# A change to a kernel

A Trainium2 kernel in raw Bass. Each change is traced through the code before it is run; then its result is given, and at the end why.

## The inputs

From the reference program:

~~~python
D_MODEL = 1024
BATCH = 1
SEQ = 256
DEPTH = 2
BLOCK = 128
EPS = 1e-6
NEG = -1e30
MLA_HEADS = 8
MLA_Q_RANK = 256
MLA_KV_RANK = 128
MLA_NOPE = 64
MLA_ROPE = 32
MLA_V = 64
MLA_WIDTH = MLA_HEADS * MLA_V
ROPE_THETA = 10000.0
SWA_HEADS = 8
SWA_KV_HEADS = 2
SWA_GROUP = SWA_HEADS // SWA_KV_HEADS
SWA_HEAD_DIM = 64
SWA_WINDOW = 128
SWA_WIDTH = SWA_HEADS * SWA_HEAD_DIM
SWA_KV_WIDTH = SWA_KV_HEADS * SWA_HEAD_DIM
DIFF_HEADS = 4
DIFF_HEAD_DIM = 64
DIFF_WIDTH = DIFF_HEADS * 2 * DIFF_HEAD_DIM
REL_BUCKETS = 32
REL_MAX_DIST = 128
REL_HEADS = SWA_HEADS + DIFF_HEADS
N_BRANCH = 3
IN_SPLITS = (MLA_Q_RANK, MLA_KV_RANK, MLA_ROPE, MLA_WIDTH,
             SWA_WIDTH, SWA_KV_WIDTH, SWA_KV_WIDTH, SWA_WIDTH,
             DIFF_WIDTH, DIFF_WIDTH, DIFF_WIDTH, DIFF_WIDTH,
             N_BRANCH * D_MODEL)
IN_COLS = sum(IN_SPLITS)
N_EVEN = (DEPTH + 1) // 2
N_ODD = DEPTH // 2
LRU_WIDTH = D_MODEL // 2
LRU_BLOCKS = 8
LRU_BLOCK = LRU_WIDTH // LRU_BLOCKS
TOP_K = 2
def setup_inputs(seed=0):
    out = dict(first_inputs(seed))
    for name, value in second_inputs(seed + 1).items():
        if name != "x":
            out[name + "_2"] = value
    return out
def setup_inputs(seed=0):
    import zlib
    import numpy as np
    out = dict(_drawn_inputs(seed))
    spreads = {}
    factors = {'g_q': 4.65,
     'sink': 8.0,
     'norm_mix_2': 2.936,
     'norm_ffn_2': 2.77,
     'norm_final_2': 8.11,
     'ev_ga_b_2': 8.0,
     'ev_gx_b_2': 8.0,
     'ev_f_b_2': 15.131,
     'od_gate_b_2': 5.156,
     'od_head_norm_2': 4.667}
    for name, (base, spread) in spreads.items():
        noise = np.random.default_rng([zlib.crc32(name.encode()), seed]).standard_normal(out[name].shape)
        drawn = base * np.exp(spread * noise) if base else spread * noise
        out[name] = __import__('jax').numpy.asarray(drawn.astype(out[name].dtype))
    for name, factor in factors.items():
        out[name] = (out[name] * factor).astype(out[name].dtype)
    return out
~~~

## The kernel

This version passes the check below. Parts that the changes do not touch are left out, as marked.

~~~python
from contextlib import ExitStack
import numpy as np
import concourse.bass as bass
from concourse import mybir
F32 = mybir.dt.float32
F32R = mybir.dt.float32r
I32 = mybir.dt.int32
U32 = mybir.dt.uint32
ALU = mybir.AluOpType
ACT = mybir.ActivationFunctionType
AX_X = mybir.AxisListType.X
P = 128
EPS = 1e-6
NEG = -1e30
HEAD = 64
ROPE = 32
def lam_init(layer):
    return 0.8 - 0.6 * float(np.exp(-0.3 * layer))
def shape_constants(S):
# ... lines 20 to 28 left out
    inv = np.float32(10000.0) ** (-np.arange(0, ROPE, 2, dtype=np.float32) / np.float32(ROPE))
# ... lines 30 to 32 left out
    for j in range(P):
        if j % ROPE < ROPE // 2:
            rot[j + ROPE // 2, j] = -1.0
        else:
            rot[j - ROPE // 2, j] = 1.0
# ... lines 38 to 47 left out
    before = (j < i)
# ... lines 49 to 53 left out
class Ticks:
    def __init__(self, known):
        self.known, self.counts = known, {}
    def tick(self, sem, *step, by=1):
        self.counts[sem.name] = self.counts.get(sem.name, 0) + by
        self.counts[(sem.name, *step)] = self.counts[sem.name]
        return by
    def when(self, sem, *step):
        return self.known.get((sem.name, *step), 1)
def two_blocks(nc, A, C, out, known):
    _, S, D = A["x"].shape
# ... lines 65 to 70 left out
    tick, when = ticks.tick, ticks.when
# ... lines 72 to 82 left out
    def sem(name):
        return ctx.enter_context(nc.semaphore(name))
# ... lines 85 to 146 left out
    before, iota = mean[256], mean[128]
    flat = place(3 * KD * S)
    gates = split(flat, 24, S)
    lines = flat[:, 0:512]
    onehot_sb, window_sb = flat[0:32, 5248:5760], None
    table = place(12, 384)
# ... lines 153 to 156 left out
    krope = place(S)
    qn, qr, kn = place(4, S), place(2, S), place(4, S)
    va = place(NT, 512)
    o = {"a": z["a"], "b": z["b"], "c": kn}
# ... lines 161 to 170 left out
    def q_full(i):
        return qn[:, i] if i < 4 else qr[:, i - 4] if i < 6 else gates[:, 12 + i]
    def k_full(i):
        return kn[:, i] if i < 4 else gates[:, 16 + i]
# ... lines 175 to 258 left out
    lines_out, table_in = sem("lines_out"), sem("table_in")
    slot_loaded = [sem(f"slot_loaded{i}") for i in range(RING)]
    consts_set, rows_ready = sem("consts_set"), sem("rows_ready")
    psum_ready = sem("psum_ready")
    act_step, dve_step, ada_step = sem("act_step"), sem("dve_step"), sem("ada_step")
    weighted_step = sem("weighted_step")
    x_ready, h_ready, sq_ready, rstd_ready = sem("x_ready"), sem("h_ready"), sem("sq_ready"), sem("rstd_ready")
    upper_ready, lower_ready = sem("upper_ready"), sem("lower_ready")
    h_upper_ready, h_split = sem("h_upper_ready"), sem("h_split")
    left_hi_ready, left_ready = sem("left_hi_ready"), sem("left_ready")
    piece_hi_ready, piece_ready = sem("piece_hi_ready"), sem("piece_ready")
    lame_ready, root_ready = sem("lame_ready"), sem("root_ready")
# ... lines 271 to 277 stand in the diff
    stat_ready, probT_ready, o_ready = sem("stat_ready"), sem("probT_ready"), sem("o_ready")
    oc_ready, y_ready, yo_ready = sem("oc_ready"), sem("y_ready"), sem("yo_ready")
    lru_act, lru_dve, lru_pool = sem("lru_act"), sem("lru_dve"), sem("lru_pool")
    flog_spread, clog_sum, clog_rows = sem("flog_spread"), sem("clog_sum"), sem("clog_rows")
    clog_ready, hidden_ready, silu_ready = sem("clog_ready"), sem("hidden_ready"), sem("silu_ready")
    gla_act, gla_dve, gstate_ready = sem("gla_act"), sem("gla_dve"), sem("gstate_ready")
    gscore_ready, go_ready = sem("gscore_ready"), sem("go_ready")
    route_ready, route_act = sem("route_ready"), sem("route_act")
    tok_ready, loaded_norm = sem("tok_ready"), sem("loaded_norm")
    pos_ready = sem("pos_ready")
    item_products, item_scalar, item_vector = sem("item_products"), sem("item_scalar"), sem("item_vector")
    expert_loaded = [sem(f"expert_loaded{i}") for i in range(ERING)]
# ... lines 290 to 319 left out
    for l in range(L):
# ... lines 321 to 328 left out
        for key, a, b in edges:
            if key in ("qb", "zb"):
                for i in range(2):
                    src = cols("w_in", l, a, b)
                    item((key + "1" * i, l), None, (KD, 256), lambda tile: [
                        (tile[:, :, P * j + HEAD * g:P * j + HEAD * g + HEAD],
                         src[:, :, HEAD * (4 * g + 2 * i + j):HEAD * (4 * g + 2 * i + j) + HEAD])
# ... lines 336 to 338 left out
            elif key == "ckv":
                src = cols("w_in", l, a, b)
                item((key, l), None, (KD, 256), lambda tile: [(tile[:, :, 0:P], src[:, :, 0:P])] + [
                    (tile[:, :, P + ROPE * j:P + ROPE * j + ROPE], src[:, :, P:P + ROPE]) for j in range(4)])
            else:
                item((key, l), cols("w_in", l, a, b))
            if key == "qb":
                uq = cols("w_uq", l, 0, 768).rearrange("p k (h d) -> p k h d", d=HEAD + ROPE)
                item(("uq", l), None, (2, 768), lambda tile: [
                    (tile[:, k, a_:b_].rearrange("p (h d) -> p h d", h=8), uq[:, k, :, c_:d_])
                    for k in range(2) for a_, b_, c_, d_ in ((0, 512, 0, HEAD), (512, 768, HEAD, HEAD + ROPE))])
                ukv = A["w_ukv"][l].rearrange("p (h d) -> p h d", d=2 * HEAD)
                item(("ukv", l), None, (2, 512), lambda tile: [
                    (tile[:, j].rearrange("p (h d) -> p h d", h=8), ukv[:, :, HEAD * j:HEAD * j + HEAD])
# ... lines 353 to 360 left out
        for b, name in (("a", "w_o_mla"), ("b", "w_o_swa"), ("c", "w_o_diff")):
            for i in range(2):
                if b == "b":
                    rows_ = A[name][l].rearrange("(g k d) n -> g d k n", g=2, d=HEAD)[:, :, :, 512 * i:512 * i + 512]
                    item(("wo" + b, l, i), None, (4, 512), lambda tile: [
                        (tile[HEAD * g:HEAD * g + HEAD], rows_[g]) for g in range(2)])
# ... lines 367 to 426 left out
    def psum(eng, *key):
        eng.wait_ge(psum_ready, when(psum_ready, *key))
        return bank[known.get(("bank", *key), 0)]
# ... lines 430 to 444 left out
    SCALE = {"a": float(HEAD + ROPE) ** -0.5, "b": HEAD ** -0.5, "c": HEAD ** -0.5, "f": HEAD ** -0.5}
    def value_cols(b, i):
        if b == "c":
            return 128, i // 2, 0
        return (HEAD, i // 2, HEAD * (i % 2)) if b == "a" else (HEAD, i % 4, HEAD * (i // 4))
# ... lines 450 to 464 left out
    def after(q):
        steps = [("y", 0)] * (q == 1)
        for n in range(NBLK):
            if q == nth[3, n, 1] + 2:
                steps += [("add", 0)] * (n == 0) + [("hid", n)] + [("gateT", 0)] * (n == 1) + [("pick", 0)] * (n == 2)
            if n + 1 < NBLK and q == nth[1, n + 1, 1] + 2:
                steps += [("hT", n)]
        if q == NH - 1:
            steps += [("xe", 0), ("hT", NBLK - 1), ("xe", 1)]
        return steps
    def span(sem):
# ... lines 476 to 483 stand in the diff
        order = {"gemm": [0, 1, 2, 3], "attn": [4, 5, 6, 7], "acc": [4, 5, 6, 7]}
        turn = {"gemm": 0, "attn": 0}
        busy = {}
        def claim(group, key, freed_by, *step):
            n = order[group][turn[group] % 4]
            turn[group] += 1
            if n in busy:
                pe.wait_ge(busy[n][0], busy[n][1])
            busy[n] = (freed_by, when(freed_by, *step))
            ticks.counts[("bank", *key)] = n
            return bank[n]
# ... lines 495 to 500 left out
        def chunk(key, group, freed_by, step, K, left, right, cols=S, rows=P, base=0, fresh=None):
            b = claim(group, key, freed_by, *step)
            for k in range(K):
                if fresh:
                    pe.wait_ge(h_ready, when(h_ready, *fresh, k))
                m = nc.tensor.matmul(b[base:base + rows, 0:cols], left(k), right(k), start=(k == 0), stop=(k == K - 1))
            m.then_inc(psum_ready, wrote(*key))
            return b
# ... lines 509 to 525 left out
        def spread(key, first, n, freed_by, *step):
            pe.wait_ge(rstd_ready, when(rstd_ready, *key))
            b = claim("gemm", ("r", *key, first), freed_by, *step)
            for t in range(n):
                m = nc.tensor.matmul(b[:, P * t:P * t + P], rtok[:, first + t:first + t + 1].broadcast_to([P, P]), ident,
# ... lines 531 to 565 left out
                        upper_used[first[tile] + j] = ticks.counts["psum_ready"]
# ... lines 567 to 612 left out
        pe.wait_ge(ident_in, when(ident_in, "all"))
# ... lines 614 to 620 left out
        pe.wait_ge(loaded_rows, when(loaded_rows, "all"))
        b = claim("gemm", ("vecs",), vecs_ready, "all")
# ... lines 623 to 629 left out
        for a in range(2):
            w = take("ada", 0, 2 * ADA_MATMUL + a)
            for j in range(2):
                for k in range(KD):
                    m = nc.tensor.matmul(b[:, 2 * a + j:2 * a + j + 1], w[:, k, P * j:P * j + P],
                                         c_act[:, k:k + 1], start=(k == 0), stop=(k == KD - 1))
        m.then_inc(psum_ready, wrote("mod", 0, ADA_MATMUL))
        for a in range(2):
            release("ada", 0, 2 * ADA_MATMUL + a)
        def scores(u):
            br, l, i, _ = u
# ... lines 641 to 646 stand in the diff
                pe.wait_ge(kb_cleared, when(kb_cleared, l))
            else:
                pe.wait_ge(kc_halves, when(kc_halves, l))
            for t in range(NT):
                s = b[:, S * t:S * t + S]
                tok = slice(P * t, P * t + P)
                if br == "a":
                    m = nc.tensor.matmul(s, q_full(i)[0:HEAD + ROPE, tok], k_full(i)[0:HEAD + ROPE], start=True, stop=True)
                elif br == "b":
                    m = nc.tensor.matmul(s, qb[:, i % 4, tok], kb_half(i // 4), start=True, stop=True)
                else:
# ... lines 658 to 685 left out
        def run_units(us, between, behind):
            for n in range(len(us) + 2):
                if n < len(us):
                    scores(us[n])
                    between(n)
                else:
                    behind(n - len(us))
                if 0 < n <= len(us) and us[n - 1][3]:
                    turn_probs(us[n - 1])
                if n > 1 and us[n - 2][3]:
                    values(us[n - 2])
        wo_slot = {}
        def branch_out(br, l, c):
# ... lines 699 to 703 left out
            chunk(("wo" + br, l, c), "gemm", y_ready, (br, l, c), 4,
# ... lines 705 to 707 left out
        def modulation(l, i):
            b = claim("gemm", ("mod", l, i), modsum_ready, l, i)
            sums = ada_sum(l, i)
            pe.wait_ge(ada_ready, when(ada_ready, l, i))
            for a in range(2):
                for j in range(2):
                    m = nc.tensor.matmul(b[:, 2 * a + j:2 * a + j + 1], sums[:, a, P * j:P * j + P], ones_sb[:, 0:1],
                                         start=True, stop=True)
            m.then_inc(psum_ready, wrote("mod", l, i))
        for l in range(L):
            if l == 0:
                for i in range(3):
                    modulation(0, i)
# ... lines 721 to 726 left out
            if l == 0:
                pe.wait_ge(loaded_bias, when(loaded_bias, "all"))
                b = claim("gemm", ("lines",), const_ready, "lines")
                nc.tensor.matmul(b[0:12, :], rel_bias_sb, onehot_sb, start=True, stop=True)\
                    .then_inc(psum_ready, wrote("lines"))
            project((("ckv", l, 0), proj_ready, (("ckv", l), 0)))
            project((("kr", l), proj_ready, (("ckv", l), 1)))
            if l == 0:
# ... lines 735 to 737 left out
                nc.tensor.matmul(b[:, 0:2 * L], ones_sb[0:HEAD, 0:P], lamp[0:HEAD, :], start=True, stop=True)\
# ... lines 739 to 748 left out
            pe.wait_ge(loaded_tables, when(loaded_tables, "all"))
            chunk(("rotk", l), "gemm", rope_ready, ("k", l), 1, lambda k: rot, lambda k: krope)
            w = take("uq", l)
            pe.wait_ge(cn_ready, when(cn_ready, "q", l, 1))
            for m_ in range(4):
                chunk(("qn", l, m_), "gemm", proj_ready, ("qn", l, m_), 2,
                      lambda k: w[:, k, P * m_:P * m_ + P], lambda k: cq[:, k])
            for m_ in range(2):
                chunk(("qr", l, m_), "gemm", proj_ready, ("qr", l, m_), 2,
                      lambda k: w[:, k, 512 + P * m_:512 + P * m_ + P], lambda k: cq[:, k])
            release("uq", l)
            for m_ in range(2):
                pe.wait_ge(proj_ready, when(proj_ready, "qr", l, m_))
                chunk(("rotq", l, m_), "gemm", rope_ready, ("q", l, 4 * m_ + 3), 1, lambda k: rot, lambda k: qrope[:, m_])
# ... lines 763 to 769 stand in the diff
                nc.tensor.matmul(b, cq[:, 2, P * t:P * t + P], w[:, 1], start=True, stop=True)\
                    .then_inc(psum_ready, wrote("va", l, t))
            release("ukv", l)
            project((("kb", l, 0), proj_ready, (("kvb", l), 0)))
            project((("vbt", l), proj_ready, (("kvb", l), 1)))
            for name in ("zb", "qc", "kc", "vc", "zc"):
                for j in range(2):
                    if name == "vc":
                        project_tokens(("vc" + "1" * j, l), ("vc", l, j), proj_ready)
                        continue
                    for n in range(2):
                        project(((name, l, 2 * j + n), z_ready if name[0] == "z" else proj_ready,
# ... lines 782 to 788 left out
                if l == 0 and name in ("zb", "qc", "kc"):
                    modulation(*{"zb": (0, 4), "qc": (0, 5), "kc": (1, 0)}[name])
            def gate_share(n):
                project((("gcols", l, n), tanh_ready, (("gcols", l, n // 2), n % 2)))
                if (l, n) in SLOW_SUMS:
                    modulation(*SLOW_SUMS[l, n])
# ... lines 795 to 800 left out
            if l == 0:
                modulation(1, 1)
# ... lines 803 to 831 left out
        pe.wait_ge(flog_spread, when(flog_spread, "all"))
        chunk(("flog",), "gemm", clog_ready, ("flog",), KD, lambda k: flogw[:, k], lambda k: h[:, k],
# ... lines 834 to 841 left out
        pe.wait_ge(loaded_block2, when(loaded_block2, "all"))
        for g in range(2):
            for c in range(4):
                if g == 0:
                    pe.wait_ge(lru_dve, when(lru_dve, "conv", c))
                chunk(("lru", g, c), "gemm", lru_act, ("gate", g, c), 1, lambda k: lru_w[:, g, c], lambda k: xc[:, c])
# ... lines 848 to 863 left out
        def fox_values(i):
            c, row = i // 2, HEAD * (i % 2)
            if row == 0:
                fox_out[0] = claim("gemm", ("o", "f", c), left_ready, "mixed", 4 + c)
            b = fox_out[0][row:row + HEAD]
# ... lines 869 to 871 left out
            v = [vf[:, t, HEAD * i:HEAD * i + HEAD] for t in range(NT)]
# ... lines 873 to 889 left out
        pe.wait_ge(clog_rows, when(clog_rows, "all"))
# ... lines 891 to 952 left out
        chunk(("lr",), "gemm", proj_ready, ("lr",), KD, lambda k: w[:, k], lambda k: h[:, k], rows=16, fresh=("mix", 1))
        release("lr")
        for name in ("gq", "gk"):
            for c in range(4):
                project_piece((name + "1" * (c // 2),), c % 2, (name, c), proj_ready,
                              fresh=("mix", 1) if (name, c) == ("gq", 0) else None)
                if (name, c) == ("gq", 0):
                    pe.wait_ge(proj_ready, when(proj_ready, "lr"))
                    pe.wait_ge(loaded_gla, when(loaded_gla, "all"))
                    for d in range(4):
                        chunk(("glog", d), "gemm", gla_act, ("glog", d), 1, lambda k: w2lr[0:16, P * d:P * d + P],
# ... lines 964 to 1069 left out
        pe.wait_ge(loaded_moe, when(loaded_moe, "all"))
        pe.wait_ge(route_ready, when(route_ready, "chosen"))
        b = claim("gemm", ("pos",), pos_ready, "all")
# ... lines 1073 to 1101 left out
        m.then_inc(item_products, tick(item_products, by=max(span(item_products), 1)))
# ... lines 1103 to 1175 left out
    def _(act):
        def fetch(s, dst, src, **how):
            act.dma_start(dst, src, **how).then_inc(s, tick(s, by=16))
# ... lines 1179 to 1181 left out
        ticks.counts[("loaded_rows", "all")] = ticks.counts["loaded_rows"]
        act.wait_ge(consts_set, when(consts_set, "eps"))
        act.wait_ge(vecs_ready, when(vecs_ready, "all"))
        nc.scalar.activation(c_t, vec("c", 0, 8), ACT.Tanh, scale=0.5).then_inc(act_step, tick(act_step, "c"))
        def modulation(l, i):
            b = psum(act, "mod", l, i)
            if l > 0:
                act.wait_ge(mod_ready, when(mod_ready, "mod", l - 1))
            nc.scalar.activation(modsum[:, 4 * i:4 * i + 4], b[:, 0:4], ACT.Copy)\
                .then_inc(modsum_ready, tick(modsum_ready, l, i))
# ... lines 1192 to 1204 left out
        def piece_upper(n):
# ... lines 1206 to 1212 left out
            nc.scalar.activation(piece_tiles(n, *src.shape[1:])[0], src, ACT.Copy)\
                .then_inc(piece_hi_ready, tick(piece_hi_ready, n))
        def form_upper(n):
# ... lines 1216 to 1221 left out
            nc.scalar.activation(split(upper[:, n % PIECES], KD, P), upper_source(n)[0], ACT.Copy)\
# ... lines 1223 to 1225 left out
        def left_upper(key, k, src, *ready):
            act.wait_ge(*ready)
            nc.scalar.activation(left_hi[:, k], src, ACT.Copy).then_inc(left_hi_ready, tick(left_hi_ready, *key, k))
        def pair_uppers(key):
            for c in range(0, KD, 2):
                act.wait_ge(h_ready, when(h_ready, *key, c + 1))
                nc.scalar.activation(left_hi[:, c:c + 2], h[:, c:c + 2], ACT.Copy)\
# ... lines 1233 to 1241 left out
        def copy_out(key, dst, n=S):
            b = psum(act, *key)
            nc.scalar.activation(dst, b[0:dst.shape[0], 0:n], ACT.Copy).then_inc(proj_ready, tick(proj_ready, *key))
# ... lines 1245 to 1261 left out
        def turned_out(u):
# ... lines 1263 to 1267 left out
            nc.scalar.activation(probsT[:, n % 2].rearrange("p a b -> p (a b)"), b, ACT.Copy)\
                .then_inc(probT_ready, tick(probT_ready, br, l, i))
        def squared_out(u):
            br, l, i, _ = u
            if br == "c":
# ... lines 1273 to 1275 left out
                nc.scalar.activation(o["c"][:, i // 2], b[:, 0:S], ACT.Copy)\
                    .then_inc(oc_ready, tick(oc_ready, "sq", l, i // 2))
        def run_units(us, between):
            for n in range(len(us) + 2):
                if n < len(us):
                    exps(us[n])
                    between(n)
                if 0 < n <= len(us) and us[n - 1][3]:
                    turned_out(us[n - 1])
                if n > 1 and us[n - 2][3]:
                    squared_out(us[n - 2])
        def gate_share(l, n):
            half_tanh(("gcols", l, n), gates[:, n])
            if n < 20:
                form_behind(("gcols", l, n // 2), n % 2)
            if (l, n) in SLOW_SUMS:
                modulation(*SLOW_SUMS[l, n])
        for l in range(L):
# ... lines 1294 to 1303 left out
            if l == 0:
# ... lines 1305 to 1307 left out
                for n, name in enumerate(("lam_q1", "lam_k1", "lam_q2", "lam_k2")):
                    fetch(loaded_bias, lamv[0:HEAD, n], A[name].rearrange("l d -> d l"),
                          allow_slow_non_contiguous=True)
                ticks.counts[("loaded_bias", "all")] = ticks.counts["loaded_bias"]
# ... lines 1312 to 1319 left out
                ticks.counts[("loaded_tables", "all")] = ticks.counts["loaded_tables"]
                modulation(0, ADA_MATMUL)
                for i in range(2):
                    modulation(0, i)
                for n in range(2):
                    form_upper(n)
                modulation(0, 2)
                for c in range(0, KD, 2):
                    act.wait_ge(h_ready, when(h_ready, "pre", l, c + 1))
                    nc.scalar.activation(h_hi(c, 2), h[:, c:c + 2], ACT.Copy)\
                        .then_inc(h_upper_ready, two(h_upper_ready, "pre", l, c))
                for n in range(2, PIECES):
                    form_upper(n)
            for c, key in enumerate((("cq", l, 0), ("cq", l, 1), ("ckv", l, 0))):
                b = psum(act, *key)
                name = ("q", l, c) if c < 2 else ("kv", l, 0)
                nc.scalar.activation(sq[:, c], b[:, 0:S], ACT.Square).then_inc(sq_ready, tick(sq_ready, *name))
                copy_out(key, cq[:, c])
                form_behind((key[0], l), key[2])
            copy_out(("kr", l), krope)
# ... lines 1340 to 1348 stand in the diff
                half_tanh(("za", l, c), z["a"][:, c])
                form_behind(("za" + "1" * (c // 2), l), c % 2)
            root("q", l, slot=1)
            root("kv", l, slot=2)
            for c in range(4):
                copy_out(("qb", l, c), qb[:, c])
            def two_heads(name, c, dst):
                b = psum(act, name, l, c)
                nc.scalar.activation(dst(2 * c)[0:HEAD], b[0:HEAD, 0:S], ACT.Copy)
                nc.scalar.activation(dst(2 * c + 1)[0:HEAD], b[HEAD:P, 0:S], ACT.Copy)\
                    .then_inc(proj_ready, tick(proj_ready, name, l, c))
            for c in range(4):
                two_heads("qn", c, q_full)
            form_behind(("qb", l), 0)
# ... lines 1363 to 1377 stand in the diff
            nc.scalar.activation(kb_half(0)[0:HEAD], b[0:HEAD, 0:S], ACT.Copy)
            nc.scalar.activation(kb_half(1)[HEAD:P], b[HEAD:P, 0:S], ACT.Copy)\
                .then_inc(proj_ready, tick(proj_ready, "kb", l, 0))
            form_behind(("kvb", l), 0)
            copy_out(("vbt", l), vbt)
            form_behind(("kvb", l), 1)
            for c in range(4):
                half_tanh(("zb", l, c), z["b"][:, c])
                form_behind(("zb" + "1" * (c // 2), l), c % 2)
                if c == 1:
# ... lines 1388 to 1396 stand in the diff
            for c in range(4):
                copy_out(("qc", l, c), qc[:, c])
                form_behind(("qc" + "1" * (c // 2), l), c % 2)
            if l == 0:
                modulation(0, 5)
            for c in range(4):
                copy_out(("kc", l, c), kc[:, c])
                form_behind(("kc" + "1" * (c // 2), l), c % 2)
            if l == 0:
                modulation(1, 0)
            for j in range(2):
                b = psum(act, "vc", l, j)
                nc.scalar.activation(vc[:, :, 256 * j:256 * j + 256], b.rearrange("p (t n) -> p t n", t=NT), ACT.Copy)\
# ... lines 1410 to 1415 stand in the diff
            run_units(units(l), lambda n: gate_share(l, n))
            if l == 0:
                modulation(1, 1)
            token_root("sub", l, n=8)
            for n in range(PIECES):
                form_upper(first["out", l, 0] + n)
            for c in range(KD):
                act.wait_ge(y_ready, when(y_ready, "sum", l, c))
                nc.scalar.activation(h_hi(c), h[:, c], ACT.Copy).then_inc(h_upper_ready, tick(h_upper_ready, "y", l, c))
            act.wait_ge(mod_ready, when(mod_ready, "gpost", l))
            for c in range(KD):
# ... lines 1427 to 1429 left out
                nc.scalar.activation(yo[:, c], b[:, 0:S], ACT.Copy, scale=gpost[:, c:c + 1])\
# ... lines 1431 to 1449 left out
        for g, name in enumerate(("ev_ga_w_2", "ev_gx_w_2")):
            for half in range(2):
                r = slice(HEAD * half, HEAD * half + HEAD)
                fetch(loaded_block2, lru_w[r, g, :, r], A[name][0].rearrange("(c a) i j -> a i c j", a=2)[half])
        ticks.counts[("loaded_block2", "all")] = ticks.counts["loaded_block2"]
        def rows_out(name, c, dst):
            b = psum(act, name, c)
            nc.scalar.activation(dst[0:HEAD, 0, c], b[0:HEAD, 0:S], ACT.Copy)
            nc.scalar.activation(dst[HEAD:P, 1, c], b[HEAD:P, 0:S], ACT.Copy)\
# ... lines 1459 to 1503 left out
        def fox_turned(i):
# ... lines 1505 to 1507 left out
            nc.scalar.activation(probsT[:, i % 2].rearrange("p a b -> p (a b)")[:, 0:3 * P], b[:, 0:3 * P], ACT.Copy)\
# ... lines 1509 to 1512 left out
        def fox_v(j):
            b = psum(act, "vf", j)
            nc.scalar.activation(vf[:, :, 256 * j:256 * j + 256], b.rearrange("p (t n) -> p t n", t=NT), ACT.Copy)\
# ... lines 1516 to 1553 left out
        ticks.counts[("loaded_gla", "all")] = ticks.counts["loaded_gla"]
# ... lines 1555 to 1559 left out
        def values_out(j):
            b = psum(act, "gv", j)
            nc.scalar.activation(gv[:, :, 256 * j:256 * j + 256], b.rearrange("p (t n) -> p t n", t=NT), ACT.Copy)\
# ... lines 1563 to 1594 left out
        def keys_out(p):
            b = psum(act, "kst", p)
            nc.scalar.activation(kstate_t[:, 2 * p:2 * p + 2].rearrange("p a b c -> p (a b c)"), b, ACT.Copy)\
# ... lines 1598 to 1601 left out
        def head_out(hd):
            b = psum(act, "go", hd)
            m = nc.scalar.activation(sq[:, 2 * hd:2 * hd + 2].rearrange("p a b -> p (a b)"), b, ACT.Square)
            for e in range(2):
                by = tick(sq_ready, "gla", hd, e)
            m.then_inc(sq_ready, 2)
            nc.scalar.activation(go[:, 2 * hd:2 * hd + 2].rearrange("p a b -> p (a b)"), b, ACT.Copy)\
# ... lines 1609 to 1630 left out
        ticks.counts[("loaded_moe", "all")] = ticks.counts["loaded_moe"]
        b = psum(act, "logits")
        nc.scalar.activation(logit_rows, b[0:NE, 0:S], ACT.Copy).then_inc(route_act, tick(route_act, "logits"))
        act.wait_ge(route_ready, when(route_ready, "diff"))
        nc.scalar.activation(route[:, 8:10, 1:2], route[:, 8:10, 0:1], ACT.Exp).then_inc(route_act, tick(route_act, "exp"))
        for name, dst in (("h", h_tok), ("x", acc)):
            for t in range(NT):
                for g in range(2):
                    b = psum(act, name + "tok", t, g)
                    nc.scalar.activation(dst[:, t, 512 * g:512 * g + 512], b, ACT.Copy)\
                        .then_inc(tok_ready, tick(tok_ready, name, t, g))
        GB = (7, 2)
        nc.scalar.activation(slot_gate, eps, ACT.Copy, scale=0.0)\
            .then_inc(item_scalar, tick(item_scalar, by=max(span(item_scalar), 1)))
# ... lines 1645 to 1647 left out
        def copy_results(sem, wait, *step):
            act.wait_ge(*wait)
            for n in range(2):
                nc.scalar.activation(y_hi[:, 512 * n:512 * n + 512], bank[4 + n], ACT.Copy, scale=slot_gate)\
                    .then_inc(sem, tick(sem, *step, n))
        with act.Fori(0, count) as i:
            for q, (w, blk, half) in enumerate(halves):
# ... lines 1655 to 1657 left out
                nc.scalar.activation(w_hi[q % 3], ring_slot(q), ACT.Copy)\
                    .then_inc(item_scalar, tick(item_scalar, "hi", q))
                for step, n in after(q):
# ... lines 1661 to 1667 left out
                    elif step == "hT":
                        act.wait_ge(item_products, at(item_products, i, "turned", n))
                        nc.scalar.activation(hT_hi.rearrange("p a b -> p (a b)"), bank[6], ACT.Copy)\
                            .then_inc(item_scalar, tick(item_scalar, "hT", n))
                    elif step == "gateT":
                        act.wait_ge(item_products, at(item_products, i, "gateT"))
                        nc.scalar.activation(gate_sink, bank[7][:, 0:S], ACT.Copy, accum_out=slot_gate)\
                            .then_inc(item_scalar, tick(item_scalar, "gateT"))
                    elif step == "xe":
                        act.wait_ge(item_products, at(item_products, i, "gather", n))
                        nc.scalar.activation(xe_hi[:, 4 * n:4 * n + 4].rearrange("p a b -> p (a b)"), bank[GB[n]],
                                             ACT.Copy).then_inc(item_scalar, tick(item_scalar, "xe", n))
# ... lines 1680 to 1689 left out
    def _(dve):
        V = nc.vector
# ... lines 1692 to 1728 left out
        def modulation(l, i):
            for k in range(KD):
                modulation_step(l, i, k)
# ... lines 1732 to 1737 left out
        V.tensor_copy(vecs[:, 0:NA + NB], b[:, 0:NA + NB]).then_inc(vecs_ready, tick(vecs_ready, "all"))
        dve.wait_ge(act_step, when(act_step, "c"))
        dve.wait_ge(vecs_ready, when(vecs_ready, "all"))
# ... lines 1741 to 1743 left out
        modulation(0, 0)
        def bias_lines():
            dve.wait_ge(loaded_bias, when(loaded_bias, "all"))
            for l in range(L):
                for j in range(2):
                    V.tensor_tensor(lamp[0:HEAD, 2 * l + j:2 * l + j + 1], lamv[0:HEAD, 2 * j, l:l + 1],
                                    lamv[0:HEAD, 2 * j + 1, l:l + 1], ALU.mult)\
                        .then_inc(const_ready, tick(const_ready, "lamp"))
            b = psum(dve, "lines")
            V.tensor_tensor(lines[0:12, :], b[0:12, :], window_sb, ALU.add)\
                .then_inc(const_ready, tick(const_ready, "lines"))
# ... lines 1755 to 1772 left out
        def twice(r):
            return r.unsqueeze(1).broadcast_to([P, 2, S])
# ... lines 1775 to 1793 left out
        def stats(u):
# ... lines 1795 to 1798 left out
            if br != "a":
                if l == 0:
                    dve.wait_ge(table_in, when(table_in, "all"))
                for t in range(NT):
                    bias = table[:, i if br == "b" else 8 + i // 2, P * (1 - t):P * (1 - t) + S]
# ... lines 1804 to 1812 left out
        def normalise(u):
            br, l, i, last = u
            n = unit_no[br, l, i]
            dve.wait_ge(exp_ready, when(exp_ready, "exp", br, l, i))
            d = den[:, n % 4]
            if br == "b":
                link(V.tensor_tensor(d, d, esink[:, n % 4], ALU.add))
            link(V.reciprocal(rden[:, n % 4], d))
            p, r = probs[:, n % 4], rden[:, n % 4]
            if br == "c" and last:
                link(V.tensor_scalar(scl[:, n % 4], r, nlam[:, l:l + 1], None, ALU.mult))
                for t in range(NT):
                    m = V.scalar_tensor_tensor(p[:, t], p[:, t], scl[:, n % 4, t:t + 1], probs[:, (n - 1) % 4, t],
                                               ALU.mult, ALU.add)
            else:
                for t in range(NT):
                    m = V.tensor_scalar(p[:, t], p[:, t], r[:, t:t + 1], None, ALU.mult)
            if last:
                m.then_inc(prob_ready, tick(prob_ready, br, l, i))
            else:
                link(m)
        def output(u):
            br, l, i, _ = u
            if br == "c":
                return
            width, c, row = value_cols(br, i)
            b = psum(dve, "o", br, l, i)
            r = slice(row, row + width)
            V.scalar_tensor_tensor(o[br][r, c], b[r, 0:S], 0.5, z[br][r, c], ALU.mult, ALU.mult)\
# ... lines 1842 to 1851 stand in the diff
                    modulation_step(*step)
                if n > 1 and us[n - 2][3]:
                    output(us[n - 2])
        def decay_rates():
            dve.wait_ge(lru_act, when(lru_act, "lam"))
            link(V.tensor_scalar(lru_s, lru_p, 2.0, None, ALU.add))
            link(V.reciprocal(lru_s, lru_s))
            link(V.tensor_tensor(lru_s, lru_s, lru_p, ALU.mult))
            link(V.tensor_tensor(lru_p, lru_s, lru_s, ALU.mult))
            link(V.memset(nsp, 1.0 / 17.0))
            for n in range(15, 0, -2):
                link(V.tensor_tensor(nsp, nsp, lru_p, ALU.mult))
# ... lines 1864 to 1886 left out
        for l in range(L):
            if l == 0:
# ... lines 1889 to 1892 left out
                modulation(l, 1)
                modulation(l, 2)
# ... lines 1895 to 1905 left out
                dve.wait_ge(loaded_tables, when(loaded_tables, "all"))
# ... lines 1907 to 1926 left out
                lower((("qb" + "1" * (c // 2), l), c % 2))
            if l == 0:
                V.scalar_tensor_tensor(lru_p, vec("ev_lambda_2", 0, 4), -1.0, vec("ev_lambda_2", 0, 4), ALU.mult, ALU.max)\
                    .then_inc(lru_dve, tick(lru_dve, "lam_abs"))
                V.tensor_scalar(halfb[:, 0:4], vec("ev_ga_b_2", 0, 4), 0.5, None, ALU.mult)
                V.tensor_scalar(halfb[:, 4:8], vec("ev_gx_b_2", 0, 4), 0.5, None, ALU.mult)
            r = inverse_root("q", l, slot=1)
            dve.wait_ge(proj_ready, when(proj_ready, "ckv", l, 0))
            for c in range(2):
                V.scalar_tensor_tensor(cq[:, c], cq[:, c], vec("g_q", 2 * l + c), r, ALU.mult, ALU.mult)\
                    .then_inc(cn_ready, tick(cn_ready, "q", l, c))
# ... lines 1938 to 1943 stand in the diff
                link(V.tensor_tensor(dst, dst, cos, ALU.mult))
                V.tensor_tensor(dst, dst, tmp[:, 0], ALU.add).then_inc(rope_ready, tick(rope_ready, *name))
                dve.wait_ge(rope_ready, when(rope_ready, *name))
            rotate(("rotk", l), krope, "k", l)
            if l == 0:
                lambdas()
            lower((("kvb", l), 0))
            for c in range(2):
                b = psum(dve, "rotq", l, c)
                V.tensor_tensor(tmp[:, 0], b[:, 0:S], sin, ALU.mult)
                link(V.tensor_tensor(qrope[:, c], qrope[:, c], cos, ALU.mult))
                for j in range(4):
                    r = slice(ROPE * j, ROPE * j + ROPE)
# ... lines 1957 to 1969 stand in the diff
            V.memset(kb_half(1)[0:HEAD], 0.0).then_inc(kb_cleared, tick(kb_cleared, l))
            for c in range(4):
                gate("zb", z["b"][:, c], l, c)
                lower((("qc" + "1" * (c // 2), l), c % 2))
                two_steps(0, 5, c)
            if l == 1:
                decay_rates()
            for c in range(4):
                lower((("kc" + "1" * (c // 2), l), c % 2))
                two_steps(1, 0, c)
            lower(*both("vc", l), *both("vc1", l))
# ... lines 1981 to 1989 left out
            def branch_in(br, c):
                b = psum(dve, "wo" + br, l, c)
                dst = h[:, c] if br == "a" else tmp[:, c % 2]
                V.scalar_tensor_tensor(dst, gates[:, KD * "abc".index(br) + c], 1.0, b[:, 0:S], ALU.add, ALU.mult)\
# ... lines 1994 to 2103 left out
        V.tensor_tensor_scan(clog, rstd[:, 1], tmp[:, 1], 0.0, ALU.mult, ALU.add)\
            .then_inc(clog_sum, tick(clog_sum, "all"))
# ... lines 2106 to 2202 left out
        dve.wait_ge(loaded_gla, when(loaded_gla, "all"))
# ... lines 2204 to 2219 left out
        def mask_scores(p):
            b = psum(dve, "gs", p)
            V.tensor_tensor(gscore[:, 2 * p:2 * p + 2].rearrange("p a b c -> p (a b) c"),
                            b.rearrange("p (a c) -> p a c", a=4), chunkmask.unsqueeze(1).broadcast_to([P, 4, P]), ALU.mult)\
# ... lines 2224 to 2316 left out
        dve.wait_ge(loaded_moe, when(loaded_moe, "all"))
# ... lines 2318 to 2322 left out
        V.tensor_scalar(second, b[:, 16:24], float(P), None, ALU.is_gt)\
            .then_inc(pos_ready, tick(pos_ready, "all"))
        dve.wait_ge(pos_ready, when(pos_ready, "all"))
# ... lines 2326 to 2334 left out
        for t in range(NT):
            m = V.scalar_tensor_tensor(part[:, :, t], item_pos[:, t, 0:NE].unsqueeze(1).broadcast_to(each), float(-P),
# ... lines 2337 to 2341 left out
        for t in range(NT):
            m = V.tensor_tensor(part[:, :, t], item_gate[:, t, 0:NE].unsqueeze(1).broadcast_to(each), mine, ALU.mult)
# ... lines 2344 to 2347 left out
        link(V.tensor_tensor(number, iota8.unsqueeze(1).broadcast_to(each), mine, ALU.mult))
# ... lines 2349 to 2360 left out
        m.then_inc(item_vector, tick(item_vector, by=max(span(item_vector), 1)))
# ... lines 2362 to 2375 left out
        with dve.Fori(0, count) as i:
            for q, (w, blk, half) in enumerate(halves):
# ... lines 2378 to 2380 left out
                for step, n in after(q):
# ... lines 2382 to 2399 left out
                    elif step == "pick":
                        for t in range(NT):
                            V.tensor_scalar(pick_tok[:, t], iota, item_pos[:, t, bass.ds(i + 1, 1)], None, ALU.is_equal)
                        dve.wait_ge(item_products, at(item_products, i, "gateT"))
                        for t in range(NT):
                            m = V.tensor_scalar(gate_tok[:, t], iota, item_pos[:, t, bass.ds(i + 1, 1)],
                                                item_gate[:, t, bass.ds(i + 1, 1)], ALU.is_equal, ALU.mult)
# ... lines 2407 to 2414 left out
        ticks.counts[("item_vector", "end")] = ticks.counts["item_vector"]
        lower_results(last_vector, lambda n: (last_scalar, when(last_scalar, "y", n)))
        for r in range(4):
            dve.wait_ge(last_products, when(last_products, r))
            add(r, last_vector)
        dve.wait_ge(last_scalar, when(last_scalar, "root"))
        V.reciprocal(ssum, ssum).then_inc(last_vector, tick(last_vector, "rstd"))
        dve.wait_ge(last_vector, when(last_vector, "rstd"))
        dve.wait_ge(loaded_norm, when(loaded_norm))
        for t in range(NT):
            V.scalar_tensor_tensor(acc[:, t], acc[:, t], ssum[:, t:t + 1], norm_row, ALU.mult, ALU.mult)\
                .then_inc(last_vector, tick(last_vector, "out", t))
# ... lines 2427 to 2432 stand in the diff
            G.tensor_copy(kc_odd[HEAD:P], kc[HEAD:P]).then_inc(kc_moved, tick(kc_moved, l))
            G.memset(kc_odd[0:HEAD], 0.0)
            pool_engine.wait_ge(kc_moved, when(kc_moved, l))
            G.memset(kc[HEAD:P], 0.0).then_inc(kc_halves, tick(kc_halves, l))
        pool_engine.wait_ge(psum_ready, when(psum_ready, "ms", "sub", L - 1))
        n = where[("flog",)]
        pool_engine.wait_ge(slot_loaded[n % RING], loaded_at[n])
        G.tensor_copy(flogw.rearrange("p k (a b) -> p k a b", b=8),
                      stream[n][0].unsqueeze(2).broadcast_to([P, KD, P // 8, 8]))\
            .then_inc(flog_spread, tick(flog_spread, "all"))
        freed_at[n] = (flog_spread, ticks.counts["flog_spread"])
        pool_engine.wait_ge(psum_ready, when(psum_ready, "ms", "mix", 0))
        G.memset(lru_w, 0.0).then_inc(lru_pool, tick(lru_pool, "cleared"))
        pool_engine.wait_ge(proj_ready, when(proj_ready, "yr", 3))
        pool_engine.wait_ge(lru_dve, when(lru_dve, "conv", 3))
        for step in range(3):
# ... lines 2449 to 2455 left out
            pool_engine.wait_ge(lru_pool, ticks.counts["lru_pool"])
        pool_engine.wait_ge(clog_sum, when(clog_sum, "all"))
        for e in range(2):
            own = 64 - 64 * e
            for dst, r, scale in ((qf, own, 1.0 / SCALE["f"]), (kf, own + 32, -1.0 / SCALE["f"])):
                G.tensor_scalar(dst[r:r + 32, e], clog[r:r + 32].unsqueeze(1).broadcast_to([32, 4, S]), scale, None,
                                ALU.mult).then_inc(clog_rows, tick(clog_rows, "all"))
                pool_engine.wait_ge(clog_rows, ticks.counts["clog_rows"])
    @block.sync
    def _(sp):
        sp.dma_start(ident, C["ident"]).then_inc(ident_in, tick(ident_in, "all", by=16))
        sp.dma_start(xin, A["x"][0].rearrange("(t p) d -> p t d", p=P)).then_inc(x_in, tick(x_in, "x", by=16))
# ... lines 2468 to 2490 left out
        def expert(i):
            return sp.value_load(item_expert[0:1, bass.ds(i, 1)].bitcast(I32), min_val=0, max_val=NE - 1)
# ... lines 2493 to 2505 left out
        sp.dma_start(norm_row, A["norm_final_2"].partition_broadcast(P)).then_inc(loaded_norm, tick(loaded_norm, by=16))
        for t in range(NT):
            sp.wait_ge(last_vector, when(last_vector, "out", t))
            sp.dma_start(out[0, P * t:P * t + P, :], acc[:, t]).then_inc(stored, tick(stored, by=16))
# ... lines 2510 to 2518 left out
def kernel(**inputs):
# ... lines 2520 to 2524 left out
    for _ in range(3):
        nc = bacc.Bacc("TRN2", target_bir_lowering=False, num_devices=1)
        A = {n: nc.dram_tensor(f"in_{n}", a.shape, mybir.dt.from_np(a.dtype), kind="ExternalInput").ap()
             for n, a in arrays.items()}
        C = {n: nc.dram_tensor(f"const_{n}", a.shape, F32, kind="ExternalInput").ap() for n, a in constants.items()}
        out = nc.dram_tensor("out", arrays["x"].shape, F32, kind="ExternalOutput").ap()
# ... lines 2531 to 2534 left out
~~~

## The check

Each version is built for the chip and then run in the instruction-level simulator with its race detector on. The run must end, and the outputs must be finite and agree with the reference within bounds. A version can fail by a data race, a semaphore race, a deadlock, NaN or inf, wrong values, a read of memory that it has not written, or a refusal by the build. The simulator fills memory that was never written with NaN and refuses most reads of bytes that still belong to an earlier tile. The race detector takes semaphore waits and drains, with what follows from them, as order. Queue order serves between TensorE's matmuls and transposes, except in the row-tile case below; on another engine it does not order a compute instruction's write after an earlier compute instruction's read, whatever the distance. It also counts as data races, when nothing orders them, two engines on one PSUM bank and 32-partition quadrant, reads included; two matmuls from different row tiles of one tiling mode into one bank and quadrant; and two Pool instructions in which different Q7 cores both read or both write the same 16 partitions, the cores being counted from each operand's start partition. A wait on an engine's compute instruction covers its earlier compute instructions. Most reads of SBUF or PSUM bytes last written under another tensor's name are refused, padding included.

## Change 1, to the kernel above

~~~diff
--- before.py
+++ after.py
@@ -271,7 +271,7 @@
     vecs_ready, mod_ready, const_ready = sem("vecs_ready"), sem("mod_ready"), sem("const_ready")
     ada_ready, modsum_ready = sem("ada_ready"), sem("modsum_ready")
     proj_ready, kb_cleared = sem("proj_ready"), sem("kb_cleared")
-    kc_moved, kc_halves = sem("kc_moved"), sem("kc_halves")
+    kc_moved, kc_halves, kn_ready = sem("kc_moved"), sem("kc_halves"), sem("kn_ready")
     tanh_ready = sem("tanh_ready")
     z_ready, cn_ready, rope_ready = sem("z_ready"), sem("cn_ready"), sem("rope_ready")
     scored, exp_ready, prob_ready = sem("scored"), sem("exp_ready"), sem("prob_ready")
@@ -476,8 +476,7 @@
         return when(sem, "end") - when(sem, "begin") if known else 0
     def at(sem, i, *step, items=0):
         return i * span(sem) + (when(sem, *step) + items * span(sem))
-    SKEW = 2 * S + 1
-    scratch = nc.dram_tensor("scratch", (12, P * SKEW), F32, kind="Internal").ap()
+    scratch = nc.dram_tensor("scratch", (12, 512), F32, kind="Internal").ap()
     block = ctx.enter_context(nc.Block())
     @block.tensor
     def _(pe):
@@ -641,6 +640,7 @@
             b = claim("attn", ("s", br, l, i), *((exp_ready, "exp", br, l, i) if br == "a" else (scored, br, l, i)))
             if br == "a":
                 pe.wait_ge(rope_ready, when(rope_ready, "q", l, i))
+                pe.wait_ge(kn_ready, when(kn_ready, l, 3))
                 pe.wait_ge(proj_ready, when(proj_ready, "krows", l))
             elif br == "b":
                 pe.wait_ge(proj_ready, when(proj_ready, "kb", l, 0))
@@ -763,7 +763,7 @@
             w = take("ukv", l)
             pe.wait_ge(cn_ready, when(cn_ready, "kv", l, 0))
             for m_ in range(4):
-                chunk(("kn", l, m_), "gemm", proj_ready, ("kn", l, m_), 1,
+                chunk(("kn", l, m_), "gemm", kn_ready, (l, m_), 1,
                       lambda k: w[:, 0, P * m_:P * m_ + P], lambda k: cq[:, 2])
             for t in range(NT):
                 b = claim("gemm", ("va", l, t), proj_ready, "va", l, t)
@@ -1340,9 +1340,7 @@
             form_behind(("ckv", l), 1)
             if l == 0:
                 act.wait_ge(const_ready, when(const_ready, "lines"))
-                act.dma_start(scratch.rearrange("i (p n) -> i p n", n=SKEW)[:, :, 0:2 * S],
-                              lines[0:12].unsqueeze(1).broadcast_to([12, P, 2 * S]))\
-                    .then_inc(lines_out, tick(lines_out, "all", by=16))
+                act.dma_start(scratch, lines[0:12, :]).then_inc(lines_out, tick(lines_out, "all", by=16))
                 b = psum(act, "lams")
                 nc.scalar.activation(lame, b[:, 0:2 * L], ACT.Exp).then_inc(lame_ready, tick(lame_ready, "lame"))
             for c in range(4):
@@ -1363,15 +1361,8 @@
             for c in range(2):
                 copy_out(("qr", l, c), qrope[:, c])
             form_behind(("qb", l), 1)
-            for c in range(4):
-                two_heads("kn", c, k_full)
             for t in range(NT):
                 copy_out(("va", l, t), va[:, t], n=512)
-            act.wait_ge(rope_ready, when(rope_ready, "k", l))
-            every = krope[HEAD:HEAD + ROPE].unsqueeze(1).broadcast_to([ROPE, 4, S])
-            nc.scalar.activation(kn[HEAD:HEAD + ROPE], every, ACT.Copy)
-            nc.scalar.activation(gates[HEAD:HEAD + ROPE, 20:24], every, ACT.Copy)\
-                .then_inc(proj_ready, tick(proj_ready, "krows", l))
             for n in range(2):
                 form_behind(("qb1", l), n)
             b = psum(act, "kb", l, 0)
@@ -1388,9 +1379,6 @@
                     copy_out(("vb", l), vb.rearrange("p a b -> p (a b)"))
             if l == 0:
                 modulation(0, 4)
-                act.wait_ge(lines_out, when(lines_out, "all"))
-                skewed = bass.AP(tensor=scratch.tensor, offset=P - 1, ap=[[SKEW - 1, P], [P * SKEW, 12], [1, 384]])
-                act.dma_start(table, skewed).then_inc(table_in, tick(table_in, "all", by=16))
                 act.wait_ge(lru_dve, when(lru_dve, "lam_abs"))
                 nc.scalar.activation(lru_p, lru_p, ACT.Exp, scale=-1.0).then_inc(lru_act, tick(lru_act, "lam"))
             act.wait_ge(rope_ready, when(rope_ready, "q", l, 7))
@@ -1410,6 +1398,11 @@
                     .then_inc(proj_ready, tick(proj_ready, "vc", l, j))
                 for n in range(2):
                     form_behind(("vc" + "1" * j, l), n)
+            act.wait_ge(rope_ready, when(rope_ready, "k", l))
+            every = krope[HEAD:HEAD + ROPE].unsqueeze(1).broadcast_to([ROPE, 4, S])
+            nc.scalar.activation(kn[HEAD:HEAD + ROPE], every, ACT.Copy)
+            nc.scalar.activation(gates[HEAD:HEAD + ROPE, 20:24], every, ACT.Copy)\
+                .then_inc(proj_ready, tick(proj_ready, "krows", l))
             for c in range(4):
                 half_tanh(("zc", l, c), z["c"][:, c])
                 form_behind(("zc" + "1" * (c // 2), l), c % 2)
@@ -1842,10 +1835,10 @@
                 .then_inc(o_ready, tick(o_ready, br, l, i))
         def run_units(us):
             for n in range(len(us) + 2):
+                if 0 < n <= len(us):
+                    normalise(us[n - 1])
                 if n < len(us):
                     stats(us[n])
-                if 0 < n <= len(us):
-                    normalise(us[n - 1])
                 if 0 < n <= 20:
                     lower((("gcols", us[0][1], (n + 3) // 2), (n + 3) % 2))
                 for step in SLOW_STEPS.get((us[0][1], n), ()):
@@ -1938,6 +1931,8 @@
             r = inverse_root("kv", l, slot=2)
             V.scalar_tensor_tensor(cq[:, 2], cq[:, 2], vec("g_kv", l), r, ALU.mult, ALU.mult)\
                 .then_inc(cn_ready, tick(cn_ready, "kv", l, 0))
+            if l == 0:
+                modulation(0, 4)
             def rotate(key, dst, *name):
                 b = psum(dve, *key)
                 V.tensor_tensor(tmp[:, 0], b[:, 0:S], sin, ALU.mult)
@@ -1957,13 +1952,16 @@
                     V.tensor_tensor(q_full(4 * c + j)[HEAD:HEAD + ROPE], qrope[r, c], tmp[r, 0], ALU.add)\
                         .then_inc(rope_ready, tick(rope_ready, "q", l, 4 * c + j))
                 dve.wait_ge(rope_ready, when(rope_ready, "q", l, 4 * c + 3))
+            for c in range(4):
+                b = psum(dve, "kn", l, c)
+                V.tensor_copy(k_full(2 * c)[0:HEAD], b[0:HEAD, 0:S])
+                V.tensor_copy(k_full(2 * c + 1)[0:HEAD], b[HEAD:P, 0:S]).then_inc(kn_ready, tick(kn_ready, l, c))
             def two_steps(lu, i, c):
                 if l == 0:
                     for k in (2 * c, 2 * c + 1):
                         modulation_step(lu, i, k)
             lower((("kvb", l), 1))
             for c in range(4):
-                two_steps(0, 4, c)
                 lower((("zb" + "1" * (c // 2), l), c % 2))
             dve.wait_ge(proj_ready, when(proj_ready, "va", l, NT - 1))
             V.memset(kb_half(0)[HEAD:P], 0.0)
@@ -2427,6 +2425,10 @@
     @block.gpsimd
     def _(pool_engine):
         G = nc.gpsimd
+        pool_engine.wait_ge(lines_out, when(lines_out, "all"))
+        for p in range(P):
+            row = bass.AP(tensor=scratch.tensor, offset=P - 1 - p, ap=[[12 * 512, 1], [512, 12], [1, 384]])
+            pool_engine.dma_start(table[p:p + 1], row).then_inc(table_in, tick(table_in, "all", by=16))
         for l in range(L):
             pool_engine.wait_ge(psum_ready, when(psum_ready, "o", "a", l, 7))
             pool_engine.wait_ge(proj_ready, when(proj_ready, "kc", l, 3))
~~~

### Trace

**Step 1. Hunks in order.**
1. New semaphore `kn_ready`.
2. `scratch` shrinks from (12, 128·513) to (12, 512) in DRAM.
3. `scores` for branch "a" gains a wait on `kn_ready` (l, 3).
4. The PE "kn" banks are now freed by `kn_ready`, not `proj_ready`.
5. ACT stores `lines[0:12, :]` once instead of 128 skewed copies.
6. ACT loses the four kn evacuations and the early krows block.
7. ACT loses its `lines_out` wait and the `table` load.
8. ACT gets the krows block after vc.
9. DVE `run_units` does `normalise(n-1)` before `stats(n)`.
10. DVE runs `modulation(0, 4)` whole, before `rotate`.
11. DVE evacuates kn; `two_steps(0, 4, c)` goes.
12. Pool waits for `lines_out` and issues 128 row loads into `table`.

**Step 2. Does the new table hold the same numbers, in bounds?** The old load read offset 127 + 512p + c within a line's block, which is 513p + (127 − p + c). Copy p of the line sat at 513p, so `table[p, i, c]` was `lines[i, 127 − p + c]`. The new row has offset 127 − p, steps [512, 12] and [1, 384], giving the same element. For p = 0 the columns are 127..510; for p = 64, 63..446; for p = 127, 0..383. All lie inside 512, and line 11 ends below 6144. Source and destination are both [1, 12, 384], and all 128 partitions are written.

**Step 3. Do the table semaphores count right?** `table_in` takes 16 × 128 = 2048, all from Pool DMAs. The key ("table_in", "all") is overwritten by each tick, so its final value is 2048, and `dve.wait_ge(table_in, when(table_in, "all"))` needs every DMA. The Trainium skill's page on DMA warns that partial counts on a shared semaphore say nothing; here only the full total is waited for. Pool reads scratch after `lines_out` reaches 16, the whole increment of the one store. The old tensor's size left with the old access patterns.

**Step 4. What went with ACT's removed `lines_out` wait?** `lines = flat[:, 0:512]` and `gates = split(flat, 24, S)` with S = 256, so lines are gates 0 and 1. ACT writes `half_tanh(("gcols", l, n), gates[:, n])` in `gate_share`, first at n = 0. The store's read of lines must finish before that. Formerly ACT waited itself. The remaining route is Pool's wait, then `table_in`, then DVE's `stats` for a unit not of branch "a", then ACT's exponentials. Each `between(n)` follows `exps(us[n])`. If the first unit is "b", the route exists provided `exps` waits for `stats`. If two "a" units lead, no printed line supplies it: kc_halves comes only after the last "a" output. The list returned by `units`, the bodies of `exps` and `half_tanh`, and most of the SP block are left out. The question stays open as the riskiest point, without a printed proof of a race.

**Step 5. Is kn complete when PE reads it?** For c = 0..3 DVE waits for ("kn", l, c), copies rows 0..63 to `k_full(2c)` and rows 64..127 to `k_full(2c+1)`, and increments on the second. A wait on the second covers the first. PE waits for (l, 3), the fourth increment of the layer, and krows for rows 64..95. Both halves are written under their own views. Only DVE increments `kn_ready`, and only ACT is shown on `proj_ready`, so no mixed increment arises.

**Step 6. Is the DVE copy legal and safe against earlier users?** VectorE may read PSUM and write SBUF; each copy has one input, 64 partitions starting at 0 or 64. Gates 20..23 overlap `onehot_sb` (columns 5248..5759). PE read that in the "lines" matmul before any kn matmul, so the psum wait closes it. In layer 1, kn was `o["c"]`, read by PE in its output projection. PE later writes kn of layer 1, and DVE waits for that.

**Step 7. Can the kn banks lock up?** PE issues rotk, qn, qr, rotq 0 and 1, kn 0..3, va 0 and 1. The rotq banks need `rope_ready`, which DVE gives before it reaches kn. With four gemm banks, va 0 reuses kn 0's bank, and DVE's copies need only that PE wrote it. `lower((("kvb", l), 1))` follows kn, while PE needs kvb after va. ACT's va copies no longer stand behind kn, so this chain runs forward.

**Step 8. Does krows arrive late or clobber anything?** ACT now writes it after vc. Its `rope_ready` ("k", l) wait travels with it, and DVE produced that long before. PE's "a" scores come after PE has issued those projections, so nothing ACT needs before krows depends on an "a" score. Rows 64..95 do not meet DVE's rows 0..63. In layer 1, ACT's krope overwrite follows a PE product that itself follows the krows wait.

**Step 9. Does the swap in `run_units` form a cycle?** At n = 0 only `stats(0)` runs; at n = 1 `normalise(0)` waits for exp 0, which uses `stats(0)`. At n = 10, `normalise(9)` needs ACT to pass the gate shares up to 8, whose weight pieces DVE lowered earlier: iteration n lowers piece n + 3, so pieces through 12 are already done. At n = len(us), only `normalise` runs. `probs[(n-1) % 4]` is unchanged for "c". No printed dependency needs `stats(n)` before exp n − 1.

**Step 10. Can `modulation(0, 4)` block the ring?** It makes the same eight steps as `two_steps(0, 4, c)`, c = 0..3, but before `rope_ready` ("k"). PE could wait for that semaphore at its fourth chunk after rotk, before releasing uq. A cycle would need the (0, 4) weights to sit behind a slot not yet freed. The stream order, RING and `modulation_step` are left out, so the printed lines neither make nor exclude that cycle. PE and ACT consume (0, 4) later, at zb, in unchanged order.

**Step 11. Neighbours on Pool.** Pool formerly began by waiting for ("o", "a", 0, 7), so the issue of 128 loads precedes its other printed work. The "lines" store depends on PE, DVE and ACT, none of which needs Pool by then. Each load has twelve 1536-byte runs, modest for the descriptor ring.

**Step 12. Weighing.** The arithmetic, counts and the kn handoff close. Two places rest on unseen lines: the lines/gates overlap (a race if "a" units lead and nothing hidden waits) and the earlier modulation (a possible lock). The riskiest access is ACT's write of `gates[:, 0]`; the line that closes it, if a "b" unit leads, is `dve.wait_ge(table_in, when(table_in, "all"))`. No printed line makes a failure certain, so a pass is forecast, with a data race as the main alternative.

Verdict before the run: it passes the check (chance of passing: 60 in 100).

### Result

The version failed with a data race.

~~~text
RaceCondition: Single-core race (core 0)
WRITE(pool) without proper synchronization with prior op READ(pool) that updates lines_out to 16, but this WRITE only waited on lines_out >= 0. The prior op is SDMA packets on HWDGE queue of Activation (qActDynamicHW) engines 0,1,2,3,4,5,6,7,8,9,10,11 (#33 on engine 0).
Prior Instruction I-9560 : ACT DMACopy wait:S[const_ready]>=5 out=[dt.float32@scratch_set:[[512, 12], [1, 512]]] in=[dt.float32@pool_set:[[28672, 12], [1, 512]]] queue=qActDynamicHW mode=Copy oob_is_err=True cce_op=AluOpType.bypass single_packet=False ant_dge_precooked=True  update:S[lines_out]+=16
Current Instruction I-9753 : ACT Activation wait:S[psum_ready]>=67 out=[dt.float32@pool_set:[[28672, 128], [1, 256]]] in=[dt.float32@bank1_set:[[512, 128], [1, 256]], 0, 0.5, 0] func=ActivationFunctionType.Tanh  update:S[tanh_ready]++1
~~~

## Trying a fix

Step 4 found this: I-9560 is the store that still reads `lines`, raising `lines_out` to 16; I-9753 is ACT's Tanh into `gates[:, 0]`, ordered by `psum_ready` >= 67 only, with `lines_out` >= 0. ACT needs its removed `lines_out` wait again before `gate_share`.

~~~diff
--- before.py
+++ after.py
@@ -1407,4 +1407,6 @@
                 half_tanh(("zc", l, c), z["c"][:, c])
                 form_behind(("zc" + "1" * (c // 2), l), c % 2)
+            if l == 0:
+                act.wait_ge(lines_out, when(lines_out, "all"))
             run_units(units(l), lambda n: gate_share(l, n))
             if l == 0:
~~~

The wait for `lines_out` at 16 stands on ACT before every gate tanh, so the writes of gates 0 and 1 follow the whole store. ACT issued that store much earlier, so the wait adds no cycle and no count. The remaining risk is a hidden second fault, in the 128 Pool loads, the moved kn copies or the swapped `normalise`; the run got as far as the first gate share, which speaks against an early lock. Chance of passing: 76 in 100.

The patched version passed the check.

The run confirms that the restored wait ends the race and that no second fault which the check finds was hidden; the patched version was not run on a chip. The cause names `gates[:, 0]` as fact, but the message prints no offset, so that is likely only. It cures the fault. The first unit's `exps` can no longer overlap the store; a wait at the top of `gate_share` for `n == 0` would leave that free.

## Why change 1 failed

The queue that issued a DMA does not by itself show later compute that the DMA has ended; here its full semaphore count does: the checker's rule and the Trainium skill's DMA page say so. Before the change, ACT took that count itself ahead of its table load, and so ahead of any gate.

On a chip the order is equally missing. The store has many projections in which to finish, so actual damage is unclear; not run.

The trace in hindsight. Step 4 found the right pair and the removed wait, then left it open; step 12 forecast a pass all the same, with no printed line that closed the pair. `units` is not printed, but `dst = h[:, c] if br == "a" else tmp[:, c % 2]` starts the branch sum with "a", and `"c": kn` puts "a" before "c", which hints at "a" first. For an "a" unit, `stats` skips the table wait, so `table_in` orders nothing for ACT's first gates. Step 4's case of two leading "a" units is narrower than needed: with one, gate 0 already follows only the exponentials of an "a" unit.

Step 6 is loose: columns 5248 to 5759 meet gates 20, 21 and 22, not 23; its conclusion does not change. The possible ring lock of step 10 is absent: the patched version keeps `modulation(0, 4)` in the same place and passes.

To carry over. When a wait on a DMA's completion moves to another engine, list every later write to the DMA's source bytes and every later access to its destination bytes that the old wait ordered, aliases included, and require a path from the completion to each. A path that exists only for some kinds of loop unit does not close it when no such unit runs before the access.
